# A change to a kernel

A Trainium2 kernel in raw Bass. Each change is traced through the code before it is run; then its result is given, and at the end why.

## The inputs

From the reference program:

~~~python
D_MODEL = 1024
BATCH = 1
SEQ = 512
DEPTH = 1
HEAD_DIM = 64
A_Q_HEADS = 8
A_KV_HEADS = 2
A_GROUP = A_Q_HEADS // A_KV_HEADS
B_GROUPS = ((128, 1), (512, 4), (2048, 16))
B_HEADS_PER_GROUP = 4
B_HEADS = B_HEADS_PER_GROUP * len(B_GROUPS)
GRID_W = 64
ROPE_THETA = 10000.0
Q_BLOCK = 128
N_EXPERTS = 16
EXPERT_FF = 1024
EC_CAPACITY_FACTOR = 2
NORM_EPS = 1e-6
NEG_INF = -1e30
A_Q_W = A_Q_HEADS * HEAD_DIM
A_KV_W = A_KV_HEADS * HEAD_DIM
B_W = B_HEADS * HEAD_DIM
B_OUT_W = B_HEADS_PER_GROUP * HEAD_DIM
N_IN = A_Q_W + 2 * A_KV_W + 3 * B_W + 2 * D_MODEL
kernel_name = "hybrid_gqa2drope_dilated_alibi_ecmoe"
_drawn_inputs = setup_inputs
def setup_inputs(seed: int = 0) -> dict:
    key = jax.random.key(seed)
    ks = jax.random.split(key, 16)
    f32 = jnp.float32
    nrm = lambda k, shape, fan_in: jax.random.normal(k, shape, f32) * (fan_in ** -0.5)
    gain = lambda k, shape: 1.0 + 0.02 * jax.random.normal(k, shape, f32)
    return {
        "x": jax.random.normal(ks[0], (BATCH, SEQ, D_MODEL), f32),
        "norm1_g": gain(ks[1], (DEPTH, D_MODEL)),
        "w_in": nrm(ks[2], (DEPTH, D_MODEL, N_IN), D_MODEL),
        "b_gates": 0.1 * jax.random.normal(ks[3], (DEPTH, 2 * D_MODEL), f32),
        "q_norm_g": gain(ks[4], (DEPTH, HEAD_DIM)),
        "k_norm_g": gain(ks[5], (DEPTH, HEAD_DIM)),
        "w_o_a": nrm(ks[6], (DEPTH, A_Q_W, D_MODEL), A_Q_W),
        "w_o_b": nrm(ks[7], (DEPTH, B_OUT_W, D_MODEL), B_OUT_W),
        "w_out": nrm(ks[8], (DEPTH, D_MODEL, D_MODEL), D_MODEL),
        "norm2_g": gain(ks[9], (DEPTH, D_MODEL)),
        "w_router": nrm(ks[10], (DEPTH, D_MODEL, N_EXPERTS), D_MODEL),
        "w_gate": nrm(ks[11], (DEPTH, N_EXPERTS, D_MODEL, EXPERT_FF), D_MODEL),
        "w_up": nrm(ks[12], (DEPTH, N_EXPERTS, D_MODEL, EXPERT_FF), D_MODEL),
        "w_down": nrm(ks[13], (DEPTH, N_EXPERTS, EXPERT_FF, D_MODEL), EXPERT_FF),
        "normf_g": gain(ks[14], (D_MODEL,)),
    }
def setup_inputs(seed=0):
    import zlib
    import numpy as np
    out = dict(_drawn_inputs(seed))
    spreads = {}
    factors = {'norm1_g': 7.175,
     'b_gates': 7.675,
     'q_norm_g': 8.0,
     'k_norm_g': 8.0,
     'norm2_g': 3.278,
     'normf_g': 2.876}
    for name, (base, spread) in spreads.items():
        noise = np.random.default_rng([zlib.crc32(name.encode()), seed]).standard_normal(out[name].shape)
        drawn = base * np.exp(spread * noise) if base else spread * noise
        out[name] = __import__('jax').numpy.asarray(drawn.astype(out[name].dtype))
    for name, factor in factors.items():
        out[name] = (out[name] * factor).astype(out[name].dtype)
    return out
~~~

## The kernel

This version passes the check below. Parts that the changes do not touch are left out, as marked.

~~~python
import math
from contextlib import ExitStack
import numpy as np
import concourse.bass as bass
from concourse import mybir
ALU = mybir.AluOpType
ACT = mybir.ActivationFunctionType
F32 = mybir.dt.float32
F32R = mybir.dt.float32r
AX = mybir.AxisListType.X
P = 128
SEQ = 512
D = 1024
NT = SEQ // P
KC = D // P
HD = 64
# ... lines 17 to 22 left out
NE = 16
FF = 1024
CAP = 2 * SEQ // NE
# ... lines 26 to 36 left out
COL_GB = COL_GA + D
RING = 4
SLOTS = 8
SCALE = HD ** -0.5
SLOPES = [2.0 ** (-8.0 * (i + 1) / B_HEADS) for i in range(B_HEADS)]
def strips_in_order():
# ... lines 43 to 48 left out
    return out + [("out", i) for i in range(D // P)]
def encoder_block(nc, x, norm1_g, w_in, b_gates, q_norm_g, k_norm_g, w_o_a, w_o_b, w_out, norm2_g,
                  w_router, w_gate, w_up, w_down, normf_g, identity, rope, distance, slots, out):
    strips = strips_in_order()
    at = {s: n for n, s in enumerate(strips)}
# ... lines 54 to 61 left out
    def sb(name, shape, kib, dt=F32):
        return nc.alloc_sbuf_tensor_at(name, [P] + shape, dt, offset=base + int(kib * KIB))
# ... lines 64 to 73 left out
    W0 = 111.5
    x_in = sb("x_in", [NT, D], W0)
    g1_row = sb("g1_row", [D], W0 + 24)
    rope_in = sb("rope_in", [2, NT, HD], W0 + 16)
    t1 = sb("t1", [A_HEADS + A_KV, HD], W0 + 16)
    t2 = sb("t2", [A_HEADS + A_KV, HD], W0 + 18.5)
    pT = sb("pT", [2, NT, SEQ], W0)
    probs_a = [sb(f"probs_a{i}", [SEQ], W0 + 16 + 2 * i) for i in range(3)]
    probs_b = [sb(f"probs_b{i}", [SEQ + 2 * P], W0 + at_) for i, at_ in enumerate((16, 19, 56))]
    vB = sb("vB", [NT, B_W], W0 + 22)
    vA = sb("vA", [NT, A_KV_W], W0 + 34)
    qA = sb("qA", [A_HEADS, SEQ], W0 + 36, F32R)
    kA = sb("kA", [A_KV, 2, SEQ], W0 + 52, F32R)
    dist = sb("dist", [NT, SEQ + 2 * P], W0 + 36)
    pT_dil = sb("pT_dil", [2, 2, SEQ], W0 + 48)
    q_parts = sb("q_parts", [2, A_HEADS, 2, HD], W0, F32R)
    k_parts = sb("k_parts", [2, A_KV, 3, HD], W0 + 8, F32R)
    squares = sb("squares", [D], W0 + 60)
    zA = sb("zA", [NT, A_HEADS + A_KV, HD], W0 + 60)
    qB = sb("qB", [NG, 2, SEQ], W0 + 60, F32R)
    kB = sb("kB", [2, NG, 2, SEQ], W0 + 72, F32R)
    qB_next = sb("qB_next", [2, SEQ], 105.5, F32R)
    stage_e = sb("stage_e", [2, SEQ], W0 + 60)
    m_a = sb("m_a", [SEQ], W0 + 48)
    m_b = sb("m_b", [SEQ], W0 + 50)
    mT_hi = sb("mT_hi", [KC, SEQ], W0 + 64, F32R)
    mT_lo = sb("mT_lo", [KC, SEQ], W0 + 80, F32R)
    x2 = sb("x2", [NT, D], 80)
    xn = sb("xn", [NT, D], 32)
    h2T = sb("h2T", [2, KC, P], 96)
    aff = sb("aff", [NT, NE], 109.5)
    pos = sb("pos", [NT, NE], 109.75)
# ... lines 106 to 129 stand in the diff
    ssq, rstd = small[:, 32:36], small[:, 36:40]
    neg_half = small[:, 40:80]
    ssqA, rstdA = small[:, 80:120], small[:, 120:160]
    nmax, rsum, rinv = small[:, 160:164], small[:, 164:168], small[:, 168:172]
    smax, ssum, sinv = small[:, 172:176], small[:, 176:180], small[:, 180:184]
    gq, gk = sb("gq", [HD], W0 + 70), sb("gk", [HD], W0 + 70.25)
    with ExitStack() as ctx:
        def sem(name):
            return ctx.enter_context(nc.semaphore(name))
        psum = ctx.enter_context(nc.psum_tensor("psum", [P, 8, 512], F32))
        bank = [psum[:, i, :] for i in range(8)]
        scores_two = [psum[:, 2 * i:2 * i + 2, :].rearrange("p b n -> p (b n)")[:, 0:SEQ + 2 * P]
                      for i in range(2)]
        turned_two = [psum[:, 4 + 2 * i:6 + 2 * i, :].rearrange("p b (k i) -> p (b k) i", i=P)
                      for i in range(2)]
        pp = bank[0:4]
        tp = bank[4:8]
        ident_in = sem("ident_in")
        g1_in = sem("g1_in")
        rope_parts_in = sem("rope_parts_in")
# ... lines 150 to 170 left out
        first_gates_open = sem("first_gates_open")
        a_sumsq = sem("a_sumsq")
        a_ms = sem("a_ms")
        a_rstd = sem("a_rstd")
        a_parts = sem("a_parts")
        a_turned = sem("a_turned")
        a_turned_read = sem("a_turned_read")
        score_done = sem("score_done")
        nmax_done = sem("nmax_done")
        exp_done = sem("exp_done")
        probs_normed = sem("probs_normed")
        probs_turned = sem("probs_turned")
        pT_done = sem("pT_done")
        pv_done = sem("pv_done")
        o_hi_done = sem("o_hi_done")
        o_lo_done = sem("o_lo_done")
        col_hi_done = sem("col_hi_done")
        branch_done = sem("branch_done")
        gates_used = sem("gates_used")
        merged = sem("merged")
# ... lines 191 to 198 stand in the diff
        rstd2 = sem("rstd2")
        xn_done = sem("xn_done")
        x2_turned = sem("x2_turned")
        h2T_act_done = sem("h2T_act_done")
        h2T_dve_done = sem("h2T_dve_done")
        w_rt_scaled = sem("w_rt_scaled")
        logits_done = sem("logits_done")
        route_turned = sem("route_turned")
        smax_done = sem("smax_done")
        sexp_done = sem("sexp_done")
        aff_done = sem("aff_done")
        eight_taken = sem("eight_taken")
        pos_done = sem("pos_done")
        pick_done = sem("pick_done")
        gathered = sem("gathered")
        xin_done = sem("xin_done")
        give_turned = sem("give_turned")
        give_done = sem("give_done")
        sig_done = sem("sig_done")
        act_done = sem("act_done")
        act_turned = sem("act_turned")
        actT_done = sem("actT_done")
        y_done = sem("y_done")
        scattered = sem("scattered")
        added = sem("added")
# ... lines 224 to 229 left out
        groups += [("gate", j, b) for j in range(KC) for b in range(2)]
        groups += [("res", p, c) for p in (0, 1) for c in range(NT)]
        groups += [("res", p, c) for p, c in ((2, 0), (2, 1), (3, 0), (3, 1), (2, 2), (3, 2), (2, 3), (3, 3))]
        g_at = {g: n for n, g in enumerate(groups)}
        bank_of = [n % 4 for n, g in enumerate(groups) if g[0] == "tok"]
        bank_of += [3, 5, 3, 5, 3, 5] + [6, 6, 0, 1, 2, 3] + [6, 6] + [i % 4 for i in range(2 * KC - 2)]
        bank_of += [i % 4 for i in range(D // P // 2 * NT)]
        by_act = [g[0] in ("tok", "gate") for g in groups]
        NA = A_HEADS * NT
        N_RES = D // P // 2 * NT
        RES0 = g_at[("res", 0, 0)]
        N_COL = 2 * NG * 2
        N_TOK = 6 * NT
        def probs_of(u):
            return (probs_a if u < NA else probs_b)[u % 3]
        def wait_probs_free(eng, u):
            before = u - 3 if u < NA else max(u - 3, NA - 1)
            if before >= 0:
                eng.wait_ge(probs_turned, before + 1)
        def column(of, u):
# ... lines 250 to 260 stand in the diff
        def filled_at(plan, g):
            return next(i for i, steps in enumerate(plan) if steps >= KC * (g + 1))
        def q_of(hp, hh, g):
            if hp and g == 0:
                return qB_next[:, hh, :]
            if hp and g == 1:
                return (oT_hi, oT_lo)[hh][:, OA + 1, :]
            return qB[:, g, hh, :]
        BY_DVE = (1, len(strips) - 1)
        def wait_split(eng, n):
            if n in BY_DVE:
                eng.wait_ge(dve_split, BY_DVE.index(n) + 1)
            else:
                eng.wait_ge(w_split, n + 1 - sum(m < n for m in BY_DVE))
        def wait_used(eng, n):
            kind, i = strips[n][0:2]
            if kind in "av":
                eng.wait_ge(proj_done, g_at[("tok", kind, i // 2, NT - 1)] + 1)
            elif kind in "qk":
                eng.wait_ge(proj_done, g_at[("col",) + strips[n]] + 1)
# ... lines 281 to 288 left out
        def _(sp):
            def load_x(c):
                sp.dma_start(x_in[:, c, :], x_t[:, c, :]).then_inc(x_tile_in[c], 16)
            def load_strip(n):
                s = strips[n]
                if n >= RING:
                    wait_split(sp, n - RING)
                raw = w_raw[:, n % RING]
                done = w_raw_in[n % RING]
                if s[0] == "wo":
                    cols = slice(P * s[1], P * (s[1] + 1))
                    sp.dma_start(raw[:, 0:OA, :], w_oa_k[:, :, cols]).then_inc(done, 16)
                    sp.dma_start(raw[:, OA:OA + OB, :], w_ob_k[:, :, cols]).then_inc(done, 16)
                    return
                if s[0] == "out":
                    sp.dma_start(raw, w_out_k[:, :, P * s[1]:P * (s[1] + 1)]).then_inc(done, 16)
                    return
                if s[0] == "q":
                    col = COL_BQ + (s[1] * B_HPG + 2 * s[2]) * HD
                elif s[0] == "k":
                    col = COL_BK + (s[1] * B_HPG + 2 * s[2]) * HD
                else:
# ... lines 311 to 318 stand in the diff
                load_strip(n)
                if n == 1:
                    for c in range(1, NT):
                        load_x(c)
                if strips[n] in (("wo", 2), ("wo", 3), ("wo", 4)):
                    sp.wait_ge(pv_done, OA + OB)
                    load_slot(strips[n][1] - 2, strips[n][1] - 2, 0)
                if strips[n] == ("out", 3):
                    sp.wait_ge(branch_done, 2 * KC)
                    sp.dma_start(x2[:, :, :], x_t).then_inc(x_again_in, 16)
                    sp.wait_ge(proj_done, g_at[("gate", KC - 1, 1)] + 1)
                    load_slot(4, 4, 0)
                if strips[n] == ("out", 5):
                    load_slot(5, 5, 0)
            sp.wait_ge(m_hi_done, KC)
# ... lines 334 to 348 stand in the diff
                sp.dma_start(out_t[:, c, :], fin[:, c, :]).then_inc(out_written, 16)
            sp.wait_ge(out_written, 16 * NT)
        @block.gpsimd
        def _(pool):
            pool.memset(neg_half, -0.5).then_inc(neg_half_set, 1)
            pool.wait_ge(neg_half_set, 1)
            def power(sums, into, n, width, counted, done, first):
                pool.tensor_scalar(into, sums, 1.0 / width, EPS, ALU.mult, ALU.add).then_inc(counted, 1)
                pool.wait_ge(counted, first + 1)
                pool.tensor_tensor(into, into, neg_half[:, 0:n], ALU.pow).then_inc(done, 1)
            def rstd_of_x(c):
                pool.wait_ge(sumsq_done, c + 1)
                power(ssq[:, c:c + 1], rstd[:, c:c + 1], 1, D, ms_done, rstd_done, c)
            def split_hi(n):
                arrived = sum(2 if t[0] == "wo" else 1 for t in strips[n % RING:n + 1:RING])
                pool.wait_ge(w_raw_in[n % RING], 16 * arrived)
                if n >= RING:
                    wait_used(pool, n - RING)
                k = OA + OB if strips[n][0] == "wo" else KC
                raw, hi = (w[:, n % RING, 0:k, :] for w in (w_raw, w_hi))
                pool.tensor_scalar(hi, raw, 1.0, 1.0, ALU.mult, ALU.mult).then_inc(w_hi_done, 1)
# ... lines 370 to 387 left out
            for c in range(NT):
                pool.wait_ge(sumsq2, c + 1)
                power(ssq[:, c:c + 1], rstd[:, c:c + 1], 1, D, ms_done, rstd2, NT + c)
            for c in range(NT):
                pool.wait_ge(ssq3, c + 1)
                power(ssq[:, c:c + 1], rstd[:, c:c + 1], 1, D, ms_done, rstd3, 2 * NT + c)
        @block.scalar
        def _(act_):
# ... lines 396 to 421 left out
            def read_tok(kind, p, c):
                n = g_at[("tok", kind, p, c)]
                src = bank[bank_of[n]][:, 0:2 * P]
# ... lines 425 to 463 left out
            def read_probs(u):
# ... lines 465 to 469 left out
                last = act_.activation(pT[:, head % 2, :, cols],
                                       tp[(0, 3)[u % 2]][:, :].rearrange("p (k i) -> p k i", i=P), ACT.Copy)
                if u >= NA:
                    last = act_.activation(pT_dil[:, head % 2, :, cols],
                                           tp[1][:, 0:2 * P].rearrange("p (g i) -> p g i", i=P), ACT.Copy)
                last.then_inc(pT_done, 1)
# ... lines 476 to 478 left out
            def high_col(g, hh):
                _, kind, grp, hp = col_groups[g]
                act_.wait_ge(proj_done, N_TOK + g + 1)
                src = bank[bank_of[N_TOK + g]]
                half = slice(HD * hh, HD * hh + HD)
                other = slice(HD - HD * hh, 2 * HD - HD * hh)
                if kind == "q":
                    last = act_.activation(q_of(hp, hh, grp)[half, :], src[half, :], ACT.Copy,
                                           scale=SCALE / SLOPES[2 * hp + hh])
                else:
                    act_.activation(kB[half, hh, grp, 0, :], src[half, :], ACT.Copy)
                    last = act_.activation(kB[other, hh, grp, 1, :], src[half, :], ACT.Copy)
                last.then_inc(col_hi_done, 1)
# ... lines 492 to 505 left out
            for hp in range(2):
                first, end = NA + 2 * NT * hp, NA + 2 * NT * (hp + 1)
# ... lines 508 to 512 left out
                for u in range(first, end + 2):
                    if u < end:
                        soft_exp(u, SEQ + 2 * P, probs_of(u)[:, :])
                    if u >= first + 2:
                        read_probs(u - 2)
                    for g in range(2):
                        if u == first + filled_at(B_FILL, g) + 2:
# ... lines 520 to 522 left out
                            else:
                                n = g_at[("gate", 0, g)]
                                act_.wait_ge(proj_done, n + 1)
                                act_.activation(stage_e[:, g, :], bank[bank_of[n]], ACT.Copy)\
                                    .then_inc(proj_read_act, 1)
            act_.wait_ge(gains_in, 16 * 2)
            for b in range(2):
                act_.wait_ge(proj_read_act, N_TOK + b + 1)
                act_.activation(stage_e[:, b, :], stage_e[:, b, :], ACT.Sigmoid,
                                bias=bg[:, KC * b:KC * b + 1]).then_inc(first_gates_open, 1)
            read_o(OA + 1)
            for j in range(KC):
                for b in range(2) if j else ():
# ... lines 536 to 538 left out
                    act_.activation(stage_e[:, b, :], bank[bank_of[n]], ACT.Sigmoid,
                                    bias=bg[:, KC * b + j:KC * b + j + 1]).then_inc(proj_read_act, 1)
                act_.wait_ge(merged, j + 1)
                act_.activation(mT_hi[:, j, :], m_a[:, :], ACT.Copy).then_inc(m_hi_done, 1)
            def square_x2(c):
                tile_summed(act_, c)
                act_.activation(xn[:, c, :], x2[:, c, :], ACT.Square,
                                accum_out=ssq[:, c:c + 1]).then_inc(sumsq2, 1)
            def read_h2(c):
                act_.wait_ge(x2_turned, c + 1)
                if c >= 2:
                    act_.wait_ge(logits_done, c - 1)
                act_.activation(h2T[:, c % 2, 0:HALF, :],
                                tp[2 * (c % 2)][:, :].rearrange("p (k i) -> p k i", i=P), ACT.Copy)\
                    .then_inc(h2T_act_done, 1)
            def route_exp(c):
                act_.wait_ge(smax_done, c + 1)
                act_.activation(logit[:, c, :], logit[:, c, :], ACT.Exp,
                                accum_out=ssum[:, c:c + 1]).then_inc(sexp_done, 1)
            for step, c in ((square_x2, 0), (square_x2, 1), (read_h2, 0), (square_x2, 2), (read_h2, 1),
                            (route_exp, 0), (read_h2, 2), (route_exp, 1), (read_h2, 3), (square_x2, 3),
                            (route_exp, 2), (route_exp, 3)):
# ... lines 561 to 592 stand in the diff
                                accum_out=ssq[:, c:c + 1]).then_inc(ssq3, 1)
        @block.tensor
        def _(pe):
            def split_product(out_, k, n_k, stat, mov):
                (s_hi, s_lo), (m_hi, m_lo) = stat, mov
                pe.matmul(out_, s_hi, m_hi, start=(k == 0), stop=False)
                pe.matmul(out_, s_hi, m_lo, start=False, stop=False)
                return pe.matmul(out_, s_lo, m_hi, start=False, stop=(k == n_k - 1))
            def keep_clock(n):
                for _ in range(n):
                    pe.transpose(bank[3][:, 0:P], ident[:, :], ident[:, :])
            def turn_x(c):
                pe.wait_ge(x_normed, c + 1)
                if c >= 2:
                    pe.wait_ge(hT_lo_done, c - 1)
                for k in range(KC):
                    t = pe.transpose(turned_two[c % 2][:, k, :], x_in[:, c, P * k:P * k + P], ident[:, :])
                t.then_inc(x_turned, 1)
            def pp_take(n):
                before = [m for m in range(n) if bank_of[m] == bank_of[n]]
# ... lines 613 to 618 left out
            def tok_group(group, n0, act_parts, parts_done=None):
# ... lines 620 to 625 left out
                for k in range(KC):
                    if parts_done is not None:
                        pe.wait_ge(parts_done, k + 1)
                    mm = split_product(bank[bank_of[n]][:, 0:2 * P], k, KC, [t[:, k, cols] for t in act_parts],
                                       [w[:, s:s + 2, k, :] for w in (w_hi, w_lo)])
                mm.then_inc(proj_done, 1)
            def col_steps(group, n0, k0, k1):
# ... lines 633 to 636 left out
                for k in range(k0, k1):
                    mm = split_product(bank[bank_of[n]], k, KC, [w[:, n0 % RING, k, :] for w in (w_hi, w_lo)],
                                       [t[:, k, :] for t in (hT_hi, hT_lo)])
                if k1 == KC:
                    mm.then_inc(proj_done, 1)
# ... lines 642 to 678 left out
            def scores_a(u):
# ... lines 680 to 682 left out
                for v in range(2):
                    mm = pe.matmul(pp[u % 3][:, :], qA[:, h, P * c:P * c + P],
                                   kA[:, h // (A_HEADS // A_KV), v, :], start=(v == 0), stop=(v == 1))
                mm.then_inc(score_done, 1)
            def scores_b(u):
# ... lines 688 to 691 left out
                for g in range(NG):
                    dst = scores_two[u % 2][:, 0:SEQ] if g == 0 else \
                        scores_two[u % 2][:, SEQ + P * (g - 1):SEQ + P * g]
                    for v in range(2):
                        keys = kB[:, head % 2, g, v, :] if g == 0 else kB[:, head % 2, g, v, cols]
                        mm = pe.matmul(dst, q_of(head // 2, head % 2, g)[:, cols], keys, start=(v == 0), stop=(v == 1))
                mm.then_inc(score_done, 1)
# ... lines 699 to 711 left out
            def values_a(i):
# ... lines 713 to 716 left out
                for k in range(NT):
                    for hh in range(2):
                        mm = pe.matmul(tp[2][HD * hh:HD * hh + HD, :], vA[:, k, HD * kv:HD * kv + HD],
                                       pT[:, hh, k, :], start=(k == 0), stop=(k == NT - 1))
                mm.then_inc(pv_done, 1)
            def values_b(hp):
# ... lines 723 to 729 left out
                for g in range(1, NG):
                    for c in range(NT):
                        for hh in range(2):
                            v0 = HD * (g * B_HPG + 2 * hp + hh)
                            cols = slice(P * c, P * c + P)
                            mm = pe.matmul(tp[2][HD * hh:HD * hh + HD, cols], vB[:, c, v0:v0 + HD],
                                           pT_dil[:, hh, g - 1, cols], start=False, stop=(g == NG - 1),
                                           skip_group_check=True)
                mm.then_inc(pv_done, 1)
# ... lines 739 to 753 left out
            for hp in range(2):
                todo = [(g, at[g[1:]]) for g in col_groups[2 * NG:2 * NG + 2]] if hp == 0 else \
                    [(("gate", 0, 0), at[("ga", 0)]), (("gate", 0, 1), at[("gb", 0)])]
                first, end = NA + 2 * NT * hp, NA + 2 * NT * (hp + 1)
                scores_b(first)
                scores_b(first + 1)
                for u in range(first, end):
                    if u + 2 < end:
                        scores_b(u + 2)
                    fill(B_FILL, u - first, todo)
# ... lines 764 to 780 left out
            for j in range(KC):
# ... lines 782 to 791 left out
                for b, (k0, k1) in enumerate(((0, OA), (OA, OA + OB))):
                    for k in range(k0, k1):
                        mm = split_product(tp[2 * (j % 2) + b][:, :], k - k0, k1 - k0,
                                           [w[:, n0 % RING, k, :] for w in (w_hi, w_lo)],
                                           [t[:, k, :] for t in (oT_hi, oT_lo)])
                    mm.then_inc(branch_done, 1)
            def turn_x2(c):
# ... lines 799 to 802 left out
                for k in range(KC):
                    t = pe.transpose(tp[2 * (c % 2) + k // HALF][:, P * (k % HALF):P * (k % HALF) + P],
                                     x2[:, c, P * k:P * k + P], ident[:, :])
                t.then_inc(x2_turned, 1)
            def route(c):
# ... lines 808 to 810 left out
                for k in range(KC):
                    mm = pe.matmul(bank[c][:, 0:NE], h2T[:, c % 2, k, :], w_rt[:, k, :],
                                   start=(k == 0), stop=(k == KC - 1))
                mm.then_inc(logits_done, 1)
# ... lines 815 to 820 left out
            turn_x2(0)
            project(3, 2)
            turn_x2(1)
            route(0)
            project(2, 3)
            turn_x2(2)
            route(1)
            project(3, 3)
            turn_x2(3)
            route(2)
            route(3)
            pe.wait_ge(aff_done, NT)
            for c in range(NT):
                t = pe.transpose(bank[0][0:NE, P * c:P * c + P], aff[:, c, :], ident[:, :])
            t.then_inc(route_turned, 1)
            for n in range(CAP // 8):
                pe.wait_ge(eight_taken, n + 1)
                keep_clock(9)
            pe.wait_ge(pos_done, 1)
            for c in range(NT):
# ... lines 841 to 876 stand in the diff
                        for pr in range(2):
                            for c in range(NT):
                                t = pe.transpose(bank[6 + pr][:, P * c:P * c + P],
                                                 pick_g[:, c, 2 * pr:2 * pr + 2, :].rearrange("p a s -> p (a s)"),
# ... lines 881 to 906 stand in the diff
                        for n in range(8):
                            c, f = divmod(n, 2)
# ... lines 909 to 914 stand in the diff
            def settle(ins):
                ins.then_inc(dve_step, 1)
                steps[0] += 1
                dve.wait_ge(dve_step, steps[0])
            dve.wait_ge(g1_in, 16)
            def norm_x(c):
                dve.wait_ge(rstd_done, c + 1)
                dve.scalar_tensor_tensor(x_in[:, c, :], x_in[:, c, :], rstd[:, c:c + 1], g1_row[:, :],
                                         ALU.mult, ALU.mult).then_inc(x_normed, 1)
            def low_hT(c):
                dve.wait_ge(hT_hi_done, c + 1)
                cols = slice(P * c, P * c + P)
                dve.tensor_tensor(hT_lo[:, :, cols], turned_two[c % 2], hT_hi[:, :, cols].bitcast(F32),
                                  ALU.subtract).then_inc(hT_lo_done, 1)
            def split_strip(n):
                if n >= RING:
                    wait_used(dve, n - RING)
                at_ = n % RING
                arrived = sum(2 if t[0] == "wo" else 1 for t in strips[at_:n + 1:RING])
                dve.wait_ge(w_raw_in[at_], 16 * arrived)
                dve.tensor_scalar(w_hi[:, at_], w_raw[:, at_], 1.0, 1.0, ALU.mult, ALU.mult)\
# ... lines 936 to 948 left out
            for n, g in enumerate((gq, gk)):
                dve.tensor_tensor(rope_t[:, n, 0, :, :], rope_in[:, 0, :, :],
                                  g[:, :].unsqueeze(1).to_broadcast([P, NT, HD]), ALU.mult)
                g_b = g[:, :].rearrange("p (a b i) -> p a b i", a=2, b=2)
                for b in range(2):
                    dst = rope_t[:, n, 1, :, :].rearrange("p c (a b i) -> p c a b i", a=2, b=2)[:, :, :, b, :]
                    src = rope_in[:, 1, :, :].rearrange("p c (a b i) -> p c a b i", a=2, b=2)[:, :, :, b, :]
                    last = dve.tensor_tensor(dst, src, g_b[:, :, 1 - b, :].unsqueeze(1)
                                             .to_broadcast([P, NT, 2, HD // 4]), ALU.mult)
            settle(last)
            NH = A_HEADS + A_KV
            dve.wait_ge(proj_read_act, 3 * NT)
            for c in range(NT):
                if c:
                    dve.wait_ge(a_sumsq, c)
                settle(dve.tensor_tensor(t1[:, :, :], zA[:, c], zA[:, c], ALU.mult))
                dve.tensor_reduce(ssqA[:, NH * c:NH * c + NH], t1[:, :, :], AX, ALU.add).then_inc(a_sumsq, 1)
            dve.wait_ge(a_sumsq, NT)
            for c in range(NT):
                dve.wait_ge(a_rstd, c + 1)
                settle(dve.tensor_tensor(zA[:, c], zA[:, c], rstdA[:, NH * c:NH * c + NH].unsqueeze(2)
                                         .to_broadcast([P, NH, HD]), ALU.mult))
                for n, h0, h1 in ((0, 0, A_HEADS), (1, A_HEADS, NH)):
                    nh = h1 - h0
                    dve.tensor_tensor(t1[:, h0:h1, :], zA[:, c, h0:h1, :],
                                      rope_t[:, n, 0, c, :].unsqueeze(1).to_broadcast([P, nh, HD]), ALU.mult)
# ... lines 975 to 977 left out
                    for b in range(2):
                        last = dve.tensor_tensor(t_b[:, :, :, b, :], z_b[:, :, :, 1 - b, :],
                                                 s_b[:, :, b, :].unsqueeze(1).to_broadcast([P, nh, 2, HD // 4]),
                                                 ALU.mult)
                settle(last)
# ... lines 983 to 994 left out
            def norm_probs(u, width):
# ... lines 996 to 998 left out
                dve.tensor_scalar(p, p, column(rinv, u), None, ALU.mult).then_inc(probs_normed, 1)
# ... lines 1000 to 1003 left out
            def low_col(g, hh):
                _, kind, grp, hp = col_groups[g]
                dve.wait_ge(col_hi_done, 2 * g + hh + 1)
                src = bank[bank_of[N_TOK + g]]
                half = slice(HD * hh, HD * hh + HD)
                other = slice(HD - HD * hh, 2 * HD - HD * hh)
                if kind == "q":
                    q = q_of(hp, hh, grp)
                    last = dve.scalar_tensor_tensor(q[other, :], src[half, :], SCALE / SLOPES[2 * hp + hh],
                                                    q[half, :].bitcast(F32), ALU.mult, ALU.subtract)
                else:
                    hi = kB[half, hh, grp, 0, :].bitcast(F32)
                    dve.tensor_tensor(kB[other, hh, grp, 0, :], src[half, :], hi, ALU.subtract)
                    last = dve.tensor_tensor(kB[half, hh, grp, 1, :], src[half, :], hi, ALU.subtract)
                if hh:
                    last.then_inc(proj_read_dve, 1)
# ... lines 1020 to 1034 left out
            for hp in range(2):
                first, end = NA + 2 * NT * hp, NA + 2 * NT * (hp + 1)
# ... lines 1037 to 1041 left out
                for u in range(first, end + 2):
# ... lines 1043 to 1049 left out
                    if first < u <= end:
                        norm_probs(u - 1, SEQ + 2 * P)
                    if hp == 0:
                        for g in range(2):
                            if u == first + filled_at(B_FILL, g) + 3:
# ... lines 1055 to 1057 left out
            for j in range(KC):
# ... lines 1059 to 1066 left out
                for b, m in enumerate((m_a, m_b)):
                    dve.tensor_tensor(m[:, :], stage_e[:, b, :], tp[2 * (j % 2) + b][:, :], ALU.mult)\
# ... lines 1069 to 1074 left out
            def add_residual(p, c):
# ... lines 1076 to 1078 left out
                dve.tensor_tensor(part, part, bank[bank_of[n]][:, 0:2 * P], ALU.add).then_inc(proj_read_dve, 1)
            def norm_x2(c):
                dve.wait_ge(rstd2, c + 1)
                dve.tensor_scalar(xn[:, c, :], x2[:, c, :], rstd[:, c:c + 1], None, ALU.mult)\
                    .then_inc(xn_done, 1)
            def read_h2(c):
# ... lines 1085 to 1087 left out
                dve.tensor_copy(h2T[:, c % 2, HALF:KC, :],
                                tp[2 * (c % 2) + 1][:, :].rearrange("p (k i) -> p k i", i=P))\
                    .then_inc(h2T_dve_done, 1)
            def route_max(c):
                dve.wait_ge(logits_done, c + 1)
                settle(dve.tensor_reduce(smax[:, c:c + 1], bank[c][:, 0:NE], AX, ALU.max, negate=True))
                dve.wait_ge(rstd2, c + 1)
                dve.tensor_scalar(logit[:, c, :], bank[c][:, 0:NE], smax[:, c:c + 1], rstd[:, c:c + 1],
                                  ALU.add, ALU.mult).then_inc(smax_done, 1)
            def route_norm(c):
                dve.wait_ge(sexp_done, c + 1)
                settle(dve.reciprocal(sinv[:, c:c + 1], ssum[:, c:c + 1]))
                dve.tensor_scalar(aff[:, c, :], logit[:, c, :], sinv[:, c:c + 1], None, ALU.mult)\
# ... lines 1101 to 1103 left out
            dve.tensor_tensor(w_rt[:, :, :], w_rt[:, :, :], g2.unsqueeze(2).to_broadcast([P, KC, NE]),
                              ALU.mult).then_inc(w_rt_scaled, 1)
# ... lines 1106 to 1124 left out
            dve.memset(zeros[0:NE, :], 0.0)
            read_h2(3)
            route_max(2)
            route_norm(2)
            route_max(3)
            route_norm(3)
            norm_x2(3)
            dve.wait_ge(route_turned, 1)
            settle(dve.tensor_copy(affT[0:NE, :].rearrange("e (i c) -> e c i", c=NT),
                                   bank[0][0:NE, :].rearrange("e (c i) -> e c i", c=NT)))
            row = affT[0:NE, :]
            for r in range(CAP // 8):
                eight = best[0:NE, 8 * r:8 * r + 8]
                settle(dve.max(eight, row))
                nxt = left[0:NE, r % 2, :]
                dve.match_replace(nxt, eight, row, -1.0).then_inc(eight_taken, 1)
                dve.wait_ge(eight_taken, r + 1)
                row = nxt
            settle(dve.tensor_scalar(taken[0:NE, :], row, 0.0, None, ALU.is_lt))
            settle(dve.tensor_tensor_scan(count[0:NE, :], taken[0:NE, :], zeros[0:NE, :], 0.0, ALU.add, ALU.add))
            dve.tensor_tensor(count[0:NE, :], count[0:NE, :], taken[0:NE, :], ALU.mult).then_inc(pos_done, 1)
            dve.wait_ge(route_turned, 2)
# ... lines 1147 to 1153 stand in the diff
                    own = pos[:, :, bass.ds(4 * q + 2 * pr, 2)].unsqueeze(3).to_broadcast(wide)
                    dve.tensor_tensor(pick[:, :, 2 * pr:2 * pr + 2, :], place, own, ALU.is_equal)\
                        .then_inc(pick_done, 1)
                dve.wait_ge(pick_done, 3 * q + 2)
                wide = [P, NT, 4, CAP]
                dve.tensor_tensor(pick_g[:, :, :, :], pick[:, :, :, :],
                                  aff[:, :, bass.ds(4 * q, 4)].unsqueeze(3).to_broadcast(wide), ALU.mult)\
                    .then_inc(pick_done, 1)
                for pr in range(2):
                    dve.wait_ge(give_turned, 2 * q + (pr + 1))
# ... lines 1164 to 1174 stand in the diff
                            c, f = divmod(n, 2)
# ... lines 1176 to 1181 stand in the diff
                dve.scalar_tensor_tensor(fin[:, c, :], x2[:, c, :], rstd[:, c:c + 1], gf[:, :],
                                         ALU.mult, ALU.mult).then_inc(fin_done, 1)
_INS = ["x", "norm1_g", "w_in", "b_gates", "q_norm_g", "k_norm_g", "w_o_a", "w_o_b", "w_out", "norm2_g",
        "w_router", "w_gate", "w_up", "w_down", "normf_g"]
def shape_constants():
    f = np.float32
    token = NT * np.arange(P)[:, None] + np.arange(NT)[None, :]
    half = HD // 2
    inv_freq = f(1.0) / (f(ROPE_THETA) ** (np.arange(0, half, 2, dtype=f) / f(half)))
    rope = np.zeros((P, 2, NT, 2, 2, HD // 4), f)
    for a, coord in enumerate((token // GRID_W, token % GRID_W)):
        angle = coord.astype(f)[..., None] * inv_freq
        rope[:, 0, :, a, :, :] = np.cos(angle)[:, :, None, :]
        rope[:, 1, :, a, 0, :] = -np.sin(angle)
        rope[:, 1, :, a, 1, :] = np.sin(angle)
    distance = np.zeros((P, NT, SEQ + 2 * P), f)
    i, j = np.arange(P)[:, None], np.arange(P)[None, :]
    for c in range(NT):
        for k in range(NT):
            far = np.abs(NT * (i - j) + c - k)
# ... lines 1202 to 1208 left out
    slots = np.tile(np.arange(1, CAP + 1, dtype=f), (P, 1))
    return {"identity": np.eye(P, dtype=f), "rope": rope.reshape(P, 2, NT, HD), "distance": distance,
            "slots": slots}
def kernel(**inputs):
# ... lines 1213 to 1220 left out
    out = nc.dram_tensor("out", (1, SEQ, D), F32, kind="ExternalOutput").ap()
# ... lines 1222 to 1224 left out
~~~

## The check

Each version is built for the chip and then run in the instruction-level simulator with its race detector on. The run must end, and the outputs must be finite and agree with the reference within bounds. A version can fail by a data race, a semaphore race, a deadlock, NaN or inf, wrong values, a read of memory that it has not written, or a refusal by the build. The simulator fills memory that was never written with NaN and refuses most reads of bytes that still belong to an earlier tile. The race detector takes semaphore waits and drains, with what follows from them, as order. Queue order serves between TensorE's matmuls and transposes, except in the row-tile case below; on another engine it does not order a compute instruction's write after an earlier compute instruction's read, whatever the distance. It also counts as data races, when nothing orders them, two engines on one PSUM bank and 32-partition quadrant, reads included; two matmuls from different row tiles of one tiling mode into one bank and quadrant; and two Pool instructions in which different Q7 cores both read or both write the same 16 partitions, the cores being counted from each operand's start partition. A wait on an engine's compute instruction covers its earlier compute instructions. Most reads of SBUF or PSUM bytes last written under another tensor's name are refused, padding included.

## Change 1, to the kernel above

~~~diff
--- before.py
+++ after.py
@@ -106,24 +106,23 @@
     slot_id = sb("slot_id", [CAP], 110)
     logit = sb("logit", [NT, NE], 110.25)
     w_rt = sb("w_rt", [KC, NE], 110.5)
-    affT = sb("affT", [SEQ], 62)
-    left = sb("left", [2, SEQ], 64)
-    taken = sb("taken", [SEQ], 68)
-    count = sb("count", [SEQ], 70)
-    zeros = sb("zeros", [SEQ], 72)
-    best = sb("best", [CAP], 74)
+    affT = sb("affT", [SEQ], 48)
+    left = sb("left", [2, SEQ], 50)
+    taken = sb("taken", [SEQ], 54)
+    count = sb("count", [SEQ], 56)
+    zeros = sb("zeros", [SEQ], 58)
+    best = sb("best", [CAP], 60)
     HALF = KC // 2
     wslot = [sb(f"wslot{i}", [HALF, D], kib) for i, kib in
-             enumerate((W0, W0 + 16, W0 + 32, W0 + 48, 0, 16, W0 + 64, W0 + 80))]
-    pick = sb("pick", [NT, 4, CAP], 48)
-    pick_g = sb("pick_g", [NT, 4, CAP], 52)
-    give = sb("give", [2, SEQ], 56)
-    xinT = sb("xinT", [2, KC, 2 * CAP], 60)
-    yE = sb("yE", [D], 68)
-    act = sb("act", [SEQ], 72)
-    sig = sb("sig", [SEQ], 74)
-    actT = sb("actT", [NT, P], 76)
+             enumerate((W0, W0 + 16, W0 + 32, W0 + 48, 0, 16, W0 + 64, W0 + 80, 64))]
+    give = sb("give", [2, SEQ], 48)
+    xinT = sb("xinT", [KC, 2 * CAP], 52)
+    yE = sb("yE", [D], 56)
+    act = sb("act", [SEQ], 60)
+    actT = sb("actT", [NT, P], 62)
     gf = sb("gf", [D], 96)
+    pick = sb("pick", [NT, 4, CAP], 100)
+    pick_g = sb("pick_g", [NT, 4, CAP], 104)
     fin = sb("fin", [NT, D], 32)
     g2 = small[:, 8:16]
     bg = small[:, 16:32]
@@ -191,8 +190,8 @@
         silu_half = sem("silu_half")
         m_hi_done = sem("m_hi_done")
         m_lo_done = sem("m_lo_done")
-        w_slot_in = [sem(f"w_slot_in{i}") for i in range(SLOTS)]
-        w_slot_used = [sem(f"w_slot_used{i}") for i in range(SLOTS)]
+        w_slot_in = [sem(f"w_slot_in{i}") for i in range(SLOTS + 1)]
+        w_slot_used = [sem(f"w_slot_used{i}") for i in range(SLOTS + 1)]
         router_in = sem("router_in")
         gf_in = sem("gf_in")
         sumsq2 = sem("sumsq2")
@@ -250,11 +249,12 @@
             return of[:, u % 4:u % 4 + 1]
         def tile_summed(eng, c):
             eng.wait_ge(proj_read_dve, N_COL + g_at[("res", 3, c)] - RES0 + 1)
-        def slot_of(i, j):
-            return (6 * i + j) % SLOTS
-        def slot_round(i, j):
-            return (6 * i + j) // SLOTS + 1
-        ROUNDS = 24 // SLOTS
+        HALVES = ((w_gate, 0), (w_up, 0), (w_gate, 1), (w_up, 1), (w_down, 0), (w_down, 1))
+        QUAD = 4 * len(HALVES)
+        def slot_of(first, m):
+            return m if first and m <= SLOTS else (m - 1) % SLOTS
+        def slot_round(first, q, m):
+            return 1 if first and m <= SLOTS else QUAD // SLOTS * q + (m - 1) // SLOTS + 1
         col_groups = [g for g in groups if g[0] == "col"]
         A_FILL = [min(2 * NG * KC, (i + 1) * 2 * NG * KC // (NA - 1)) for i in range(NA)]
         B_FILL = [3, 6, 8, 8, 11, 14, 16, 16]
@@ -311,8 +311,8 @@
                     col = {"a": COL_A, "v": COL_BV, "ga": COL_GA, "gb": COL_GB}[s[0]] + P * s[1]
                 sp.dma_start(raw, w_in_k[:, :, col:col + P]).then_inc(done, 16)
             def load_slot(slot, half, e):
-                rows = (w_gate, w_up, w_down)[half // 2][0, e]\
-                    .rearrange("(h k p) n -> h p k n", h=2, p=P)[half % 2]
+                matrix, h = HALVES[half]
+                rows = matrix[0, e].rearrange("(h k p) n -> h p k n", h=2, p=P)[h]
                 sp.dma_start(wslot[slot][:, :, :], rows).then_inc(w_slot_in[slot], 16)
             load_x(0)
             for n in range(len(strips)):
@@ -334,15 +334,16 @@
             sp.wait_ge(m_lo_done, KC)
             load_slot(3, 3, 0)
             sp.wait_ge(proj_done, len(groups))
-            for i in (6, 7):
+            for i in (6, 7, 8):
                 load_slot(i, i - 6, 1)
             def load_again(q, m):
-                sp.wait_ge(w_slot_used[m % SLOTS], ROUNDS * q + m // SLOTS)
-                load_slot(m % SLOTS, m % 6, 4 * q + m // 6)
+                slot = (m - 1) % SLOTS
+                sp.wait_ge(w_slot_used[slot], QUAD // SLOTS * q + (m - 1) // SLOTS)
+                load_slot(slot, m % len(HALVES), 4 * q + m // len(HALVES))
             with sp.Fori(0, NE // 4 - 1) as q:
-                for m in range(SLOTS, 24 + SLOTS):
+                for m in range(SLOTS + 1, QUAD + SLOTS + 1):
                     load_again(q, m)
-            for m in range(SLOTS, 24):
+            for m in range(SLOTS + 1, QUAD):
                 load_again(NE // 4 - 1, m)
             for c in range(NT):
                 sp.wait_ge(fin_done, c + 1)
@@ -561,32 +562,36 @@
                 step(c)
             act_.wait_ge(logits_done, NT)
             act_.dma_start(gf[:, :], normf_g.partition_broadcast(P)).then_inc(gf_in, 16)
-            with act_.Fori(0, NE // 4) as q:
+            def experts(q, first):
                 def read_gathered(pr, b):
                     act_.wait_ge(gathered, 4 * q + (2 * pr + b + 1))
                     for k in range(HALF):
-                        last = act_.activation(xinT[:, pr, HALF * b + k, :], bank[4 + b][:, P * k:P * k + P],
+                        last = act_.activation(xinT[:, HALF * b + k, :], bank[4 + b][:, P * k:P * k + P],
                                                ACT.Copy, scale=g2[:, HALF * b + k:HALF * b + k + 1])
                     last.then_inc(xin_done, 1)
                 read_gathered(0, 0)
                 read_gathered(0, 1)
                 for i in range(4):
-                    act_.wait_ge(w_slot_used[slot_of(i, 1)], ROUNDS * q + slot_round(i, 1))
-                    if i:
-                        act_.wait_ge(act_done, 4 * q + i)
-                    act_.activation(sig[:, :], bank[0][:, :], ACT.Sigmoid).then_inc(sig_done, 1)
+                    gate_end, down_end = 6 * i + 2, 6 * i + 5
+                    act_.wait_ge(w_slot_used[slot_of(first, gate_end)], slot_round(first, q, gate_end))
+                    if i or not first:
+                        act_.wait_ge(act_turned, 4 * q + i)
+                    act_.activation(act[:, :], bank[0][:, :], ACT.Sigmoid).then_inc(sig_done, 1)
                     if i == 1:
                         read_gathered(1, 0)
                         read_gathered(1, 1)
                     act_.wait_ge(act_turned, 4 * q + (i + 1))
                     act_.activation(actT[:, :, :], bank[2][:, :].rearrange("p (k i) -> p k i", i=P), ACT.Copy)\
                         .then_inc(actT_done, 1)
-                    act_.wait_ge(w_slot_used[slot_of(i, 5)], ROUNDS * q + slot_round(i, 5))
+                    act_.wait_ge(w_slot_used[slot_of(first, down_end)], slot_round(first, q, down_end))
+                    if i % 2 == 0:
+                        act_.wait_ge(added, 16 * q + (8 * (i // 2) + 1))
                     rows = slice(CAP * (i % 2), CAP * (i % 2) + CAP)
                     act_.activation(yE[rows, 0:SEQ], bank[3][0:CAP, :], ACT.Copy)
                     act_.activation(yE[rows, SEQ:D], bank[3][CAP:2 * CAP, :], ACT.Copy).then_inc(y_done, 1)
-                    if i % 2:
-                        act_.wait_ge(scattered, 16 * q + 8 * (i // 2 + 1))
+            experts(0, True)
+            with act_.Fori(1, NE // 4) as q:
+                experts(q, False)
             for c in range(NT):
                 act_.wait_ge(added, NE // 2 * 8 - 8 + 2 * (c + 1) + 1)
                 act_.activation(fin[:, c, :], x2[:, c, :], ACT.Square,
@@ -841,36 +846,37 @@
                 t = pe.transpose(bank[1][:, NE * c:NE * c + NE],
                                  count[0:NE, :].rearrange("e (i c) -> e c i", c=NT)[:, c, :], ident[0:NE, 0:NE])
             t.then_inc(route_turned, 1)
-            with pe.Fori(0, NE // 4) as q:
-                def gather(pr):
+            def experts(q, first):
+                def gather(pr, b):
                     pe.wait_ge(pick_done, 3 * q + (pr + 1))
-                    for b in range(2):
-                        if pr:
-                            pe.wait_ge(xin_done, 4 * q + (b + 1))
-                        for k in range(HALF):
-                            for c in range(NT):
-                                mm = pe.matmul(bank[4 + b][:, P * k:P * k + P],
-                                               xn[:, c, P * (HALF * b + k):P * (HALF * b + k) + P],
-                                               pick[:, c, 2 * pr:2 * pr + 2, :],
-                                               start=(c == 0), stop=(c == NT - 1))
-                        mm.then_inc(gathered, 1)
-                gather(0)
+                    if pr:
+                        pe.wait_ge(xin_done, 4 * q + (b + 1))
+                    for k in range(HALF):
+                        for c in range(NT):
+                            mm = pe.matmul(bank[4 + b][:, P * k:P * k + P],
+                                           xn[:, c, P * (HALF * b + k):P * (HALF * b + k) + P],
+                                           pick[:, c, 2 * pr:2 * pr + 2, :],
+                                           start=(c == 0), stop=(c == NT - 1))
+                    mm.then_inc(gathered, 1)
+                def half_product(i, j, m, stat):
+                    s = slot_of(first, 6 * i + j)
+                    pe.wait_ge(w_slot_in[s], 16 * slot_round(first, q, 6 * i + j))
+                    h = HALVES[j][1]
+                    for k in range(HALF):
+                        for f in range(2):
+                            mm = pe.matmul(bank[m][CAP * f:CAP * f + CAP, :], stat(h, k),
+                                           wslot[s][:, k, SEQ * f:SEQ * f + SEQ],
+                                           start=(h == 0 and k == 0), stop=(h == 1 and k == HALF - 1))
+                    mm.then_inc(w_slot_used[s], 1)
                 for i in range(4):
-                    if i % 2 == 0:
-                        pe.wait_ge(xin_done, 4 * q + (i + 2))
-                    for m in range(2):
-                        for k in range(KC):
-                            half = 2 * m + k // HALF
-                            s = slot_of(i, half)
-                            if k % HALF == 0:
-                                pe.wait_ge(w_slot_in[s], 16 * ROUNDS * q + 16 * slot_round(i, half))
-                            for f in range(2):
-                                mm = pe.matmul(bank[m][CAP * f:CAP * f + CAP, :],
-                                               xinT[:, i // 2, k, CAP * (i % 2):CAP * (i % 2) + CAP],
-                                               wslot[s][:, k % HALF, SEQ * f:SEQ * f + SEQ],
-                                               start=(k == 0), stop=(k == KC - 1))
-                            if k % HALF == HALF - 1:
-                                mm.then_inc(w_slot_used[s], 1)
+                    for h in range(2):
+                        if i == 0:
+                            gather(0, h)
+                        if i % 2 == 0:
+                            pe.wait_ge(xin_done, 4 * q + (i + h + 1))
+                        for m in range(2):
+                            half_product(i, 2 * h + m, m, lambda h, k: xinT[:, HALF * h + k,
+                                                                           CAP * (i % 2):CAP * (i % 2) + CAP])
                     if i == 0:
                         pe.wait_ge(pick_done, 3 * q + 3)
                         pe.wait_ge(added, 16 * q + 1)
@@ -881,26 +887,17 @@
                                                  ident[:, :])
                             t.then_inc(give_turned, 1)
                     if i == 1:
-                        gather(1)
+                        gather(1, 0)
+                        gather(1, 1)
                     pe.wait_ge(act_done, 4 * q + (i + 1))
                     for k in range(NT):
                         t = pe.transpose(bank[2][:, P * k:P * k + P], act[:, P * k:P * k + P], ident[:, :])
                     t.then_inc(act_turned, 1)
                     pe.wait_ge(actT_done, 4 * q + (i + 1))
-                    if i:
+                    if i or not first:
                         pe.wait_ge(y_done, 4 * q + i)
-                    for k in range(KC):
-                        half, kk = 4 + k // HALF, k % HALF
-                        s = slot_of(i, half)
-                        if kk == 0:
-                            pe.wait_ge(w_slot_in[s], 16 * ROUNDS * q + 16 * slot_round(i, half))
-                        for f in range(2):
-                            mm = pe.matmul(bank[3][CAP * f:CAP * f + CAP, :],
-                                           actT[:, kk, CAP * (k // HALF):CAP * (k // HALF) + CAP],
-                                           wslot[s][:, kk, SEQ * f:SEQ * f + SEQ],
-                                           start=(k == 0), stop=(k == KC - 1))
-                        if kk == HALF - 1:
-                            mm.then_inc(w_slot_used[s], 1)
+                    for h in range(2):
+                        half_product(i, 4 + h, 3, lambda h, k: actT[:, k, CAP * h:CAP * h + CAP])
                     if i % 2:
                         pe.wait_ge(y_done, 4 * q + (i + 1))
                         pe.wait_ge(give_done, 2 * q + 2)
@@ -909,6 +906,9 @@
                             pe.wait_ge(added, 16 * q + (8 * (i // 2) + max(n - 1, 0) + 1))
                             pe.matmul(bank[6 + n % 2][:, :], give[:, i // 2, P * c:P * c + P],
                                       yE[:, SEQ * f:SEQ * f + SEQ], start=True, stop=True).then_inc(scattered, 1)
+            experts(0, True)
+            with pe.Fori(1, NE // 4) as q:
+                experts(q, False)
         @block.vector
         def _(dve):
             steps = [0]
@@ -1147,7 +1147,7 @@
             dve.tensor_copy(pos[:, :, :], bank[1][:, 0:NT * NE].rearrange("p (c e) -> p c e", e=NE))\
                 .then_inc(added, 1)
             dve.wait_ge(added, 1)
-            with dve.Fori(0, NE // 4) as q:
+            def experts(q, first):
                 wide = [P, NT, 2, CAP]
                 place = slot_id[:, :].unsqueeze(1).unsqueeze(1).to_broadcast(wide)
                 for pr in range(2):
@@ -1164,11 +1164,10 @@
                     dve.tensor_copy(give[:, pr, :], bank[6 + pr][:, :]).then_inc(give_done, 1)
                 for i in range(4):
                     dve.wait_ge(sig_done, 4 * q + (i + 1))
-                    if i:
-                        dve.wait_ge(act_turned, 4 * q + i)
-                    dve.tensor_tensor(act[:, :], sig[:, :], bank[0][:, :], ALU.mult).then_inc(silu_half, 1)
+                    dve.tensor_tensor(act[:, :], act[:, :], bank[0][:, :], ALU.mult).then_inc(silu_half, 1)
                     dve.wait_ge(silu_half, 4 * q + (i + 1))
-                    dve.wait_ge(w_slot_used[slot_of(i, 3)], ROUNDS * q + slot_round(i, 3))
+                    up_end = 6 * i + 3
+                    dve.wait_ge(w_slot_used[slot_of(first, up_end)], slot_round(first, q, up_end))
                     dve.tensor_tensor(act[:, :], act[:, :], bank[1][:, :], ALU.mult).then_inc(act_done, 1)
                     if i % 2:
                         for n in range(8):
@@ -1176,6 +1175,9 @@
                             dve.wait_ge(scattered, 16 * q + (8 * (i // 2) + n + 1))
                             part = x2[:, c, SEQ * f:SEQ * f + SEQ]
                             dve.tensor_tensor(part, part, bank[6 + n % 2][:, :], ALU.add).then_inc(added, 1)
+            experts(0, True)
+            with dve.Fori(1, NE // 4) as q:
+                experts(q, False)
             dve.wait_ge(gf_in, 16)
             for c in range(NT):
                 dve.wait_ge(rstd3, c + 1)
~~~

### Trace

1. Hunks in order.
 - Addresses: affT..best go from 62-74 KiB to 48-60. A ninth `wslot` takes 64. `pick` goes to 100 and `pick_g` to 104. `xinT` loses a buffer and `sig` is dropped.
 - Semaphores: `w_slot_in` and `w_slot_used` get nine entries.
 - `HALVES`, `QUAD`, `slot_of` and `slot_round` are new.
 - SP: half order, nine first loads, `load_again` from m = 9.
 - ACT: first quad peeled, sigmoid into `act`, new `added` wait before `yE`.
 - PE: `gather(pr, b)` and `half_product`, peeled.
 - DVE: peeled, in-place product on `act`.

2. Slots. Does the mapping agree between loader and user?
 - First quad, m = 0..8: slots 0..8, round 1. m = 9 gives slot 0 round 2, m = 16 slot 7 round 2, m = 17 slot 0 round 3, m = 23 slot 6 round 3.
 - q = 1: m = 0 gives (-1) % 8 = 7, round 3 + (-1) + 1 = 3. Slot 7 was used at m = 7 and m = 16, so this is its third use. m = 1 gives slot 0 round 4, after 0, 9 and 17.
 - Loader: m = 9 waits `w_slot_used[0]` >= 1. m = 24 waits slot 7 >= 23 // 8 = 2 and loads half 0 of expert 4. m = 32 waits slot 7 >= 3 and loads half 2 of expert 5. The next trip begins at global 33.
 - The last loop runs m = 9..23 with q = 3, ending at expert 15, half 5.
 - Slot 8 is loaded once, with expert 1 half 2, which is m = 8. The counts agree.

3. Half order. `half_product(i, 2 * h + m, m, ...)` takes j = 0 (gate, h0), 1 (up, h0), 2 (gate, h1), 3 (up, h1), and `h = HALVES[j][1]` agrees. Start falls at h 0, k 0 and stop at h 1, k 3. Banks 0 and 1 interleave, but they are different banks, and the two f halves write partitions 0-63 and 64-127, so no `first_mm` clears an open group (Trainium skill, PSUM page). ACT waits for 6i+2, the end of gate, and DVE for 6i+3, the end of up. Closed.

4. Single `xinT`. Can `read_gathered(1, b)` overwrite data expert 1 still reads? PE issues `gather(1, 0)` after expert 1's four half products, and ACT waits `gathered` >= 4q+3, which covers those earlier matmuls. For the next quad, `gather(0, 0)` follows expert 3's products. Bank 4's earlier reader is covered by `xin_done` 4q+3, awaited at i = 2, h = 0, and bank 5's by 4q+4 at h = 1. Closed.

5. `act` in place. ACT's sigmoid at (q, i) waits `act_turned` >= 4q+i, so the previous transposes have read `act`; DVE waits `sig_done`. Bank 0 is rewritten only after PE waited `act_done` of the previous expert. The first sigmoid skips the wait, but `best` at 60 was DVE's, and `pick_done`, then PE, then `w_slot_used` order it.

6. `yE` and bank 3. At i = 0 ACT waits `added` >= 16q+1, which means the pos copy plus every earlier add, each behind its scatter. At i = 2 it waits 16q+9, that is eight adds after expert 1. Odd i writes the other row half. PE waits `y_done` >= 4q+i before bank 3. Is there a cycle at i = 2? DVE's eight adds need only expert 1's scatter, which PE issues before expert 2. No cycle.

7. The 48-64 area. `give` 48-52 covers `affT` and half of `left`, both read last under `settle` or an awaited `eight_taken`. `xinT` 52-56 and `yE` 56-60 cover `left`, `taken`, `count` and `zeros`, whose last readers are DVE before `pos_done` or PE's `count` transposes before `gather`. `actT` 62-64 lies on none of `affT`..`best`. Slot 8 at 64-80 ends where `x2` starts, and its load follows `proj_done` >= len(groups).

8. `pick` at 100: NT*4*CAP*4 = 4096 bytes, 100-104, on `h2T` (96-104). DVE waited `logits_done` 4 in `route_max(3)`, so PE has finished with `h2T`. `gf` fills 96-100. Closed.

9. `pick_g` at 104-108. Who owns those bytes? `qB_next` spans 105.5-109.5 and is dead by then. That leaves 104-105.5. The definitions of `small` and `ident` are among lines 64-73, left out, so only the space budget of printed lines can place them.
 - `small` reaches column 184, so at least 736 bytes. It holds `g2`, `bg` and `rstd`, and lives to the end. `ident` is 512 bytes and is read by the `give` transposes in every quad.
 - `small` cannot lie under anything that is written while it lives. Slots 4 and 5 fill 0-32, `xn` 32-48, the moved buffers and slot 8 48-80, `x2` 80-96, `gf` and `pick` 96-104. `qB_next` fills 105.5-109.5 and aff..w_rt 109.5-111. Slots 0-3, 6 and 7 fill 111.5-207.5.
 - The holes are 104-105.5 (1536 bytes), 111-111.5 (512 bytes) and the space above 207.5. `small` does not fit in 512 bytes. Above 207.5, 736 bytes would end at 208.22 KiB, past the roughly 208 KiB usable on the SBUF page of the Trainium skill, before `base` is added.
 - So `small` belongs in 104-105.5, and that `qB_next` begins at 105.5 agrees with it. `ident` probably stands beside it.

10. Consequence. In `experts(0, True)` DVE writes 1024 elements per partition of `pick_g` after `pick_done` 2, covering 104-108. PE at the same time runs sixteen gather matmuls, then signals `gathered` 1. ACT then runs `scale=g2[:, ...]`, and `g2 = small[:, 8:16]`. That read waits only for `gathered`, which rests on `pick_done` >= 1, so nothing orders it with the `pick_g` write: a race as well. In time the DVE pass should end before sixteen matmuls do, so ACT finds bytes last written as `pick_g`. Later reads of `rstd` and `ssq` meet the same bytes; those at the end are ordered after the write. If `ident` shares the hole, the `give` transposes, behind `pick_done` 3q+3, read it overwritten for certain.

11. Weighing. Slots, rounds, banks and handshakes all close. The one fault is `pick_g` at 104 lying on the constants the expert loop still reads. It rests on a space sum, since the placement itself is left out, so some doubt remains. The forecast is a refused read of bytes now held by another tensor, with the unordered `g2` read as the rival way to fail.

Verdict before the run: it reads memory that it has not written, or goes out of bounds (chance of passing: 35 in 100).

### Result

The version failed with a data race.

~~~text
RaceCondition: Single-core race (core 0)
READ(small_57) without proper synchronization with prior op WRITE(pick_g_119) which is DVE instruction #378, but this READ is only synchronized with DVE instructions through #376.
Prior Instruction I-5875 : DVE TensorTensor wait:S[pick_done]>=2 out=[dt.float32@pick_g_119_set:[[1024, 128], [1, 1024]]] in=[dt.float32@pick_118_set:[[1024, 128], [1, 1024]], dt.float32@aff_92_set:[[64, 128], [16, 4], [1, 4], [0, 64]]] op=AluOpType.mult  update:S[pick_done]++1
Current Instruction I-1321 : ACT Activation wait:S[gathered]>=1 out=[dt.float32@xinT_113_set:[[1024, 128], [1, 128]]] in=[dt.float32@psum_set+2048:[[4096, 128], [1, 128]], 0, dt.float32@small_57_set+8:[[256, 128], [1, 1]], 0] func=ActivationFunctionType.Copy 
~~~

## Trying a fix

Trace steps 9 and 10 found it: `pick_g_119` at 104 overlays `small_57`, and the ACT copy's `g2` scale reads it while synchronized only through DVE #376, before write #378. A repair needs a home, not an order: the dead `qB_next` range at 105.5 is exactly 4096 bytes.

~~~diff
--- before.py
+++ after.py
@@ -123,5 +123,5 @@
     gf = sb("gf", [D], 96)
     pick = sb("pick", [NT, 4, CAP], 100)
-    pick_g = sb("pick_g", [NT, 4, CAP], 104)
+    pick_g = sb("pick_g", [NT, 4, CAP], 105.5)
     fin = sb("fin", [NT, D], 32)
     g2 = small[:, 8:16]
~~~

`pick_g` now fills 105.5 to 109.5 KiB, ending where `aff` starts. The last `qB_next` reads are score matmuls, long before the `logits_done` waits in DVE's `route_max`, so its writes are ordered. Slot, bank and handshake counts recheck. The risk is a left-out tile in that range, or a fault in the peeled loop that the early stop hid; both look smaller than the evidence for a pass. Chance of passing: 87 in 100.

The patched version passed the check.

The pass confirms that `pick_g` at 105.5 overlaps nothing still in use in the checked run; it shows neither where `small` starts nor whether `ident` was overlaid, and the patched version was not run on a chip. It cures the fault by removing the overlap and adds no wait. The overlap of the `pick_g` write with the gathers stays, and so does the whole change.

## Why change 1 failed

The rule that decides is the check's: two engines' overlapping accesses, one of them a write, need waits or drains, with what follows from them, to order them. Before the change `pick_g` stood at 52-56 KiB, apart from `small`, so the `g2` read and the `pick_g` write needed no order.

A chip would be harmed (not run): no printed line refills `g2`, so later quads scale by `pick_g` data whatever the first quad's timing.

The trace in hindsight. Step 11 ranked wrongly. Steps 9 and 10 had the cause, and step 10 says "nothing orders it with the `pick_g` write: a race as well". Step 11 then made "a refused read" first and the race "the rival".

The refusal at this read needs the write to land before it, a timing guess about sixteen matmuls. The missing order holds on every schedule: the read rests on `pick_done` 1, while the write raises `pick_done` to 3 when it ends, so the race should have come first. The message agrees that the write ran earlier, yet reports a race.

Step 10 is also loose on the end: `ssq` and `rstd` are rewritten before their last reads. The constant likely harmed there is `neg_half`, set once by `pool.memset` and used in the final `power` calls. Step 9's 736 bytes was a lower bound; the message's row step of 256 gives 1024. Step 1 calls `slot_of` and `slot_round` new, but the diff redefines existing functions, which has no part in the failure. The possible `ident` overlap is not shown by the run; in the patched version `pick_g` leaves 104-105.5 altogether.

To carry over. When a buffer is moved by hand-set address, add up its bytes against constants still read later, then compare the exact semaphore counts behind each read and write. If nothing that the check takes as order stands between them, forecast a race before a stale read that depends on timing. An ordered write would still destroy a constant that is read later.
